# A change to a kernel

A Trainium2 kernel in raw Bass. Each change is traced through the code before it is run; then its result is given, and at the end why.

## The inputs

From the reference program:

~~~python
D_MODEL = 1024
BATCH = 1
SEQ = 1024
DEPTH = 2
CHUNK = 64
Q_BLOCK = 128
HEAD_DIM = 64
ROT_DIM = HEAD_DIM // 4
ROPE_THETA = 500000.0
EPS = 1e-6
N_FOX_HEADS = 8
N_DSA_HEADS = 8
N_IDX_HEADS = 8
IDX_DIM = 64
TOPK_MAX = 256
FOX_W = N_FOX_HEADS * HEAD_DIM
DSA_W = N_DSA_HEADS * HEAD_DIM
EVEN_SIZES = (FOX_W, FOX_W, FOX_W, N_FOX_HEADS,
              DSA_W, HEAD_DIM, HEAD_DIM,
              N_IDX_HEADS * IDX_DIM, IDX_DIM, N_IDX_HEADS)
EVEN_IN = FOX_W * 3 + N_FOX_HEADS + DSA_W + 2 * HEAD_DIM + N_IDX_HEADS * IDX_DIM + IDX_DIM + N_IDX_HEADS
EVEN_MIX = FOX_W + DSA_W
N_SWA_HEADS = 16
N_SWA_KV = 2
WINDOW = 128
WINDOW_CHUNKS = WINDOW // CHUNK
ODD_SIZES = (N_SWA_HEADS * HEAD_DIM, N_SWA_KV * HEAD_DIM, N_SWA_KV * HEAD_DIM)
ODD_IN = N_SWA_HEADS * HEAD_DIM + 2 * N_SWA_KV * HEAD_DIM
ODD_MIX = N_SWA_HEADS * HEAD_DIM
D_FF = 2816
CONV_W = 3
N_EVEN = (DEPTH + 1) // 2
N_ODD = DEPTH // 2
kernel_name = 'hybrid_fox_dsa_swa_convffn'
F32 = jnp.float32
def setup_inputs(seed: int = 0) -> dict:
    key = jax.random.key(seed)
    ks = jax.random.split(key, 16)
    n = jax.random.normal
    x = n(ks[0], (BATCH, SEQ, D_MODEL), F32)
    positions = (jax.random.randint(ks[1], (BATCH, 1), 0, 4096)
                 + jnp.arange(SEQ)[None, :]).astype(jnp.int32)
    norm_gains = 1.0 + 0.05 * n(ks[2], (DEPTH, 4, D_MODEL), F32)
    even_w_in = n(ks[3], (N_EVEN, D_MODEL, EVEN_IN), F32) * D_MODEL ** -0.5
    even_b_forget = 3.0 + 0.5 * n(ks[4], (N_EVEN, N_FOX_HEADS), F32)
    even_w_out = n(ks[5], (N_EVEN, EVEN_MIX, D_MODEL), F32) * EVEN_MIX ** -0.5
    odd_w_qkv = n(ks[6], (N_ODD, D_MODEL, ODD_IN), F32) * D_MODEL ** -0.5
    odd_sinks = 0.5 * n(ks[7], (N_ODD, N_SWA_HEADS), F32)
    odd_w_out = n(ks[8], (N_ODD, ODD_MIX, D_MODEL), F32) * ODD_MIX ** -0.5
    ffn_w_in = n(ks[9], (DEPTH, D_MODEL, 2 * D_FF), F32) * D_MODEL ** -0.5
    ffn_conv_w = n(ks[10], (DEPTH, CONV_W, 2 * D_FF), F32) * CONV_W ** -0.5
    ffn_conv_b = 0.01 * n(ks[11], (DEPTH, 2 * D_FF), F32)
    ffn_w_out = n(ks[12], (DEPTH, D_FF, D_MODEL), F32) * D_FF ** -0.5
    return {'x': x, 'positions': positions, 'norm_gains': norm_gains,
            'even_w_in': even_w_in, 'even_b_forget': even_b_forget, 'even_w_out': even_w_out,
            'odd_w_qkv': odd_w_qkv, 'odd_sinks': odd_sinks, 'odd_w_out': odd_w_out,
            'ffn_w_in': ffn_w_in, 'ffn_conv_w': ffn_conv_w, 'ffn_conv_b': ffn_conv_b,
            'ffn_w_out': ffn_w_out}
def setup_inputs(seed=0):
    import zlib
    import numpy as np
    out = dict(_drawn_inputs(seed))
    spreads = {}
    factors = {'odd_sinks': 8.0, 'ffn_conv_b': 4.343}
    for name, (base, spread) in spreads.items():
        noise = np.random.default_rng([zlib.crc32(name.encode()), seed]).standard_normal(out[name].shape)
        drawn = base * np.exp(spread * noise) if base else spread * noise
        out[name] = __import__('jax').numpy.asarray(drawn.astype(out[name].dtype))
    for name, factor in factors.items():
        out[name] = (out[name] * factor).astype(out[name].dtype)
    return out
~~~

## The kernel

This version passes the check below. Parts that the changes do not touch are left out, as marked.

~~~python
from contextlib import ExitStack
from itertools import accumulate
import numpy as np
import concourse.bass as bass
from concourse import mybir
F32 = mybir.dt.float32
F32R = mybir.dt.float32r
BF16 = mybir.dt.bfloat16
I32 = mybir.dt.int32
U32 = mybir.dt.uint32
ALU = mybir.AluOpType
ACT = mybir.ActivationFunctionType
AX = mybir.AxisListType
P = 128
T = 1024
D = 1024
KT = D // P
TB = T // P
HALF = 512
HD = 64
CHUNK = 64
# ... lines 22 to 25 left out
NH = 8
# ... lines 27 to 33 left out
K_ID, K_TRI, K_SWA, K_DSA1, K_CHUNK = 0, 128, 256, 512, 640
K_FREQ, K_EPS, K_ONE, K_NROW, K_BIT, K_END = 768, 769, 770, 771, 780, 812
def constants():
# ... lines 37 to 42 left out
    kk = np.arange(2 * P)[None, :] // CHUNK - 2
# ... lines 44 to 56 left out
class Stage:
    used = []
    def __init__(self, nc, name):
        self.nc, self.name, self.ctx = nc, name, ExitStack()
    def __enter__(self):
        return self
    def __exit__(self, *a):
        return self.ctx.__exit__(*a)
    def sb(self, name, shape, dt=F32, side="left"):
        return self.ctx.enter_context(self.nc.sbuf_tensor(f"{self.name}_{name}", shape, dt, side=side))
    def ps(self, name, shape):
        return self.ctx.enter_context(self.nc.psum_tensor(f"{self.name}_{name}", shape, F32))
    def sem(self, name):
        Stage.used.append(self.nc.alloc_semaphore(f"{self.name}_{name}"))
        return Stage.used[-1]
    @staticmethod
    def recycle(nc):
        nc.clear_and_free_semaphores(Stage.used)
        nc.all_engine_barrier()
        Stage.used = []
class Halves:
    def __init__(self, hi, lo):
        self.hi, self.lo = hi, lo
# ... lines 80 to 88 left out
def halves(r):
    return slice(HD * r, HD * r + HD), slice(HD * (1 - r), HD * (1 - r) + HD)
# ... lines 91 to 99 left out
def swap_halves(sp, dst, src, landed):
    for base in (0, HD):
        for r in range(2):
            to, of = base + ROT // 2 * r, base + ROT // 2 * (1 - r)
            sp.dma_start(dst[to:to + ROT // 2, :], src[of:of + ROT // 2, :]).then_inc(landed, 16)
def in_order(text):
    return [(w.rstrip("0123456789"), int(w[len(w.rstrip("0123456789")):])) for w in text.split()]
LAST_STEPS = in_order(
    "step0 corner0 step1 corner1 first0 step2 mix0 first1 step3 add0 step4 corner2 second0 step5 mix1 first2 step6 scale0 step7 add1 "
# ... lines 109 to 116 stand in the diff
    FV_AT = (2, 3, 0, 1)
    EARLY = 2
    def __init__(self, st, w):
        self.raw = [st.sb(f"raw{s}", [P, KT, P], side="right") for s in range(2)]
        self.w_hi, self.w_lo = st.sb("w_hi", [P, 4, KT, P], F32R, side="right"), st.sb("w_lo", [P, 4, KT, P], F32R, side="right")
        self.prod = [st.ps(f"prod{s}", [P, T]) for s in range(2)]
# ... lines 123 to 126 left out
    def pieces(self, n):
        if n == self.N_KEY:
            return [(C_IK, HD, 0), (C_DK, HD, HD)]
        if n == self.N_MISC:
            return [(C_FLOG, 32, 0), (C_IW - 24, 32, 32), (C_DV, HD, HD)]
# ... lines 132 to 139 left out
        for c, width, to in self.pieces(n):
# ... lines 141 to 151 left out
    def first_half(self, pe, n, k, act):
        out = self.prod[n][:, 0:HALF]
# ... lines 154 to 156 left out
def setup_stage(nc, block, g, x, positions, norm_gains, conv_w, conv_b, b_forget, consts, gain, act, fw):
    with Stage(nc, "setup") as st:
# ... lines 159 to 161 left out
        grow = st.sb("grow", [P, D])
# ... lines 163 to 167 left out
        ps = [st.ps(f"ps{i}", [P, KT, P]) for i in range(2)]
        pt = fw.prod[1][:, HALF:T]
        const_in, x_in, small_in, pos_in = st.sem("const_in"), [st.sem(f"x_in{b}") for b in range(TB)], st.sem("small_in"), st.sem("pos_in")
        gain_in = st.sem("gain_in")
# ... lines 172 to 177 left out
        def _(sp):
            xv = x[0].rearrange("(b p) d -> p b d", p=P)
            for b in range(TB):
                sp.dma_start(xin[:, b, :], xv[:, b, :]).then_inc(x_in[b], 16)
                if b == 0:
                    sp.dma_start(g.const[:], consts).then_inc(const_in, 16)
# ... lines 184 to 196 left out
            sp.wait_ge(turns_out, 48)
            sp.wait_ge(plain, 2)
            for r in (0, ROT // 2, HD, HD + ROT // 2):
                sp.dma_start(g.sin[r:r + ROT // 2, :], g.turn_dram[0 if r % HD else 2]).then_inc(fw.turns_in, 16)
# ... lines 201 to 211 stand in the diff
            def root(b):
                sc.wait_ge(x_in[b], 16)
                if b:
                    sc.wait_ge(sq_done, b)
                sc.activation(junk[:], xin[:, b, :], ACT.Square, accum_out=ss[:, b:b + 1]).then_inc(sq_done, 1)
                sc.wait_ge(sq_done, b + 1)
                sc.activation(std[:, b:b + 1], ss[:, b:b + 1], ACT.Sqrt, bias=g.const[:, K_EPS:K_EPS + 1],
                              scale=1.0 / D).then_inc(std_done, 1)
            sc.wait_ge(const_in, 16)
            sc.activation(warm[:], g.const[:, K_ONE:K_ONE + 1], ACT.Sqrt)
# ... lines 222 to 237 left out
        def _(pe):
            pe.wait_ge(const_in, 16)
            ident = g.const[:, K_ID:K_ID + P]
            for b in range(TB):
# ... lines 242 to 244 left out
                for k in range(KT):
                    mm = pe.transpose(ps[b % 2][:, k, :], h[:, b % 2, k * P:(k + 1) * P], ident)
# ... lines 247 to 260 left out
        def _(dve):
            steps = [0]
            def link(ins):
                steps[0] += 1
                ins.then_inc(ang_step, 1)
                dve.wait_ge(ang_step, steps[0])
# ... lines 267 to 291 left out
            dve.wait_ge(gain_in, 16)
# ... lines 293 to 321 left out
def even_front_stage(nc, block, g, fw, act, fqk, dq, fv, kk, dv, iw, isc, packs, select, rounds, pre, heads):
    N_KEY, N_MISC, N_IQ, N_FQK, N_DQ, N_FV = fw.N_KEY, fw.N_MISC, fw.N_IQ, fw.N_FQK, fw.N_DQ, fw.N_FV
    ROPED = [N_KEY] + [N_IQ + i for i in range(4)] + [N_DQ + i for i in range(4)]
    BLOCKS = range(2, TB)
    NB = len(BLOCKS)
    steps = [(h, b) for h in range(NH) for b in BLOCKS]
# ... lines 328 to 344 left out
    with Stage(nc, "front") as st:
# ... lines 346 to 376 left out
        def _(sp):
# ... lines 378 to 401 left out
            sp.dma_start(pre.negc[0][:], g.negc_dram[0:1, :].partition_broadcast(P)).then_inc(pre_bias, 16)
        @block.scalar
        def _(sc):
            def hi(n):
                fw.hi(sc, n)
            def take(n):
# ... lines 408 to 410 left out
                if n == N_FQK + 1:
                    sc.wait_ge(summed, len(steps))
                if n == N_FQK + 2:
                    sc.wait_ge(dots_done, len(steps))
                if n == N_FQK + 4:
                    sc.wait_ge(stored, 16)
                if n == N_FQK + 6:
                    sc.wait_ge(summed, len(steps))
# ... lines 419 to 436 left out
            for r in range(2):
                sc.activation(k_hi[HD * r:HD * r + HD, :], kk[0:HD, :], ACT.Copy).then_inc(key_hi, 1)
# ... lines 439 to 444 left out
            sc.activation(forget, forget, ACT.Ln, bias=g.const[0:NH, K_ONE:K_ONE + 1]).then_inc(forget_exp, 1)
# ... lines 446 to 457 left out
            def pre_pack(b):
# ... lines 459 to 461 left out
                if b < 2:
                    pack_hi(sc, pre.q[h], heads[h][0], h % 2).then_inc(pre_hi, 1)
                elif b == 2:
                    sc.activation(pre.mask_id[:], ident, ACT.Copy).then_inc(pre_hi, 1)
                    sc.activation(pre.mask[:], g.const[:, K_TRI:K_TRI + P], ACT.Copy).then_inc(pre_hi, 1)
                elif b <= 6:
                    own, other = halves(h % 2)
                    if b < 6:
                        sc.activation(pre.k_hi[h][own if b % 2 else other, :], heads[h][2][own, :], ACT.Copy).then_inc(pre_hi, 1)
# ... lines 471 to 480 left out
            for b in range(TB):
                sc.wait_ge(ones_set, b + 2)
                sc.wait_ge(fv_done, b + 1)
                sc.activation(fv[:, b, :, 0:HD], fv_ps(b).rearrange("p (h d) -> p h d", h=NH), ACT.Copy).then_inc(fv_taken, 1)
# ... lines 485 to 492 left out
        def _(pool):
            pool.wait_ge(fw.act_ready, TB)
            pool.memset(rot_in_fqk, 0.0).then_inc(cleared, 1)
            pool.memset(dv[:, :, HD:VW], 1.0).then_inc(ones_set, 1)
            for n in [*range(2, BY_DVE[0]), *range(BY_DVE[-1] + 1, fw.N_ALL)]:
# ... lines 498 to 500 left out
                if n == N_DQ:
                    pool.wait_ge(dots_done, len(steps))
                    pool.memset(rot_in_fv, 0.0).then_inc(cleared, 1)
            def set_ones(b):
                pool.wait_ge(rope_done, ROPED.index(N_DQ) + 1 + min(3, (NH * VW * (b + 1) - 1) // T))
                pool.memset(fv[:, b, :, HD:VW], 1.0).then_inc(ones_set, 1)
            def pre_query(h, r):
                pool.wait_ge(pre_hi, h + 1)
                pool.wait_ge(select.minus_ready, r + 1)
                pack_lo(pool, pre.q[h], heads[h][0], h % 2).then_inc(pre_lo, 1)
            def pre_keys(h, i, r):
                own = halves(h % 2)[0]
                pool.wait_ge(pre_hi, 2 * h + 5)
                pool.wait_ge(select.minus_ready, r + 1)
# ... lines 515 to 615 left out
        def _(dve):
# ... lines 617 to 633 left out
            def take_misc():
                v = bank("turn", N_MISC)[:].rearrange("p (b c) -> p b c", b=TB)
                dve.wait_ge(misc_turned, 1)
                dve.tensor_copy(dv[:, :, 0:HD], v[:, :, HD:P]).then_inc(misc_taken, 1)
                dve.tensor_scalar(iw[:], v[:, :, HD - NH:HD], float(NH ** -0.5), None, ALU.mult).then_inc(misc_taken, 1)
# ... lines 639 to 666 left out
            for r in range(2):
                dve.wait_ge(key_hi, r + 1)
                dve.tensor_tensor(k_lo[HD * r:HD * r + HD, :], kk[0:HD, :], k_hi[0:HD, :].bitcast(F32), ALU.subtract).then_inc(key_lo, 1)
# ... lines 670 to 691 left out
            dve.wait_ge(summed, len(steps))
# ... lines 693 to 703 left out
    pre.hi_done, pre.lo_done, pre.bias_in, pre.fv_done, pre.fv_taken = pre_hi, pre_lo, pre_bias, fv_done, fv_taken
FIRST_ROPED = 13
SIGNS_BY_TILE = (0, 2, 4, 6, 8, 10, 12, 14, 16, 18, 20)
EARLY_ROUNDS = 26
KB = 1024
class OddFront:
# ... lines 710 to 712 left out
    PAIRS, ROWS = 4, 8
# ... lines 714 to 719 left out
    def __init__(self, nc, g, st, base, act, new_act, w, sinks, early, w_mix, mix_rows, x_src, x_mid, gains, ps, stats, x_in, x_out, gain_in,
# ... lines 721 to 723 left out
        self.x_src, self.x_mid, self.gains, self.ps = x_src, x_mid, gains, ps
        self.x_in, self.x_out, self.gain_in = x_in, x_out, gain_in
# ... lines 726 to 767 left out
        self.S, self.TR = ([ps[i][:, HALF * h:HALF * h + HALF] for h in range(2)] for i in (0, 1))
        self.O, self.U, self.Y = ps[2][:, 0:HALF], ps[2][:, HALF:T], ps[3]
# ... lines 770 to 777 left out
        self.T_ready, self.copied, self.O_ready, self.den_ready, self.inv_ready, self.O_taken = (
            st.sem(x) for x in ("T_ready", "copied", "O_ready", "den_ready", "inv_ready", "O_taken"))
# ... lines 780 to 821 left out
    def sync(self, sp, load_up):
# ... lines 823 to 832 left out
        for n in range(self.EARLY, self.N_ALL):
# ... lines 834 to 837 left out
            if n == self.EARLY + 1:
                sp.dma_start(self.sink[:].rearrange("p i s -> p (i s)"), self.sinks.partition_broadcast(P)).then_inc(self.sink_in, 16)
# ... lines 840 to 842 left out
        for k in range(KT):
            for i, r in enumerate(self.mix_rows(k)):
                sp.dma_start(self.mraw[k][HD * i:HD * i + HD, :], self.w_mix[r:r + HD, :]).then_inc(self.m_in[k], 16)
        sp.wait_ge(self.q_lo, 32)
        sp.wait_ge(self.v_turned, 2)
        sp.dma_start(self.g1[:], self.gains[0].partition_broadcast(P)).then_inc(self.gain_in, 16)
        sp.dma_start(self.g2[:], self.gains[1].partition_broadcast(P)).then_inc(self.gain_in, 16)
# ... lines 850 to 860 left out
    def scalar(self, sc, split_w):
# ... lines 862 to 873 left out
        def pack_keys():
            sc.wait_ge(self.rope_done, 1)
            for kv in range(2):
                for r in range(2):
                    sc.activation(self.k_hi[kv][HD * r:HD * r + HD, :], self.dest(N_KEY)[HD * kv:HD * kv + HD, :], ACT.Copy).then_inc(self.key_hi, 1)
# ... lines 879 to 893 left out
        def copy(n):
# ... lines 895 to 898 left out
            sc.activation(self.pT[n % 2][0:nk].rearrange("p a b -> p (a b)"), self.TR[n % 2][0:nk, :], ACT.Copy).then_inc(self.copied, 1)
# ... lines 900 to 979 left out
    def gpsimd(self, pool):
# ... lines 981 to 986 left out
        pool.memset(self.v_even[:, :, :, HD:VW], 1.0).then_inc(self.ones_set, 1)
        pool.memset(self.v_odd[:, :, :, HD:VW], 1.0).then_inc(self.ones_set, 1)
# ... lines 989 to 1013 left out
    def tensor(self, pe):
# ... lines 1015 to 1066 left out
        def values(n):
# ... lines 1068 to 1073 left out
            if n >= 1:
                pe.wait_ge(self.O_taken, n)
# ... lines 1076 to 1105 left out
    def turn_parts(self, pe, n):
        ident = self.g.const[:, K_ID:K_ID + P]
        for kind, i in self.slot_uses(n):
# ... lines 1109 to 1115 left out
            if kind == "o":
                pe.wait_ge(self.O_taken, 4 * b + 2 * half + 2)
# ... lines 1118 to 1127 left out
    def vector(self, dve, up_lo):
# ... lines 1129 to 1164 left out
        def normalise(n):
# ... lines 1166 to 1170 left out
            dve.tensor_tensor(one(self.den), sums[:, :, HD:VW], one(self.es), ALU.add).then_inc(self.den_ready, 1)
# ... lines 1172 to 1176 left out
            dve.tensor_tensor(self.o[:, c % 2, 4 * kv:4 * kv + 4, :], sums[:, :, 0:HD], one(self.inv).to_broadcast([P, self.PAIRS, HD]),
                              ALU.mult).then_inc(self.O_taken, 1)
# ... lines 1179 to 1189 left out
        def first(b):
            if b == 0:
                dve.wait_ge(self.gain_in, 32)
# ... lines 1193 to 1228 left out
        for i, v in enumerate((self.v_even, self.v_odd)):
            blocks = TB - i
            dve.wait_ge(self.v_turned, i + 1)
            dve.tensor_copy(v[:, :, :, 0:HD], self.aux[i][:, 0:blocks * P].rearrange("p (b h d) -> p b h d", b=blocks, h=2)).then_inc(self.v_taken, 1)
# ... lines 1233 to 1256 left out
class Selection:
    ROUNDS = 31
    ORDER = (7, 2, 6, 3, 5, 4)
    BLOCKS = range(2, TB)
# ... lines 1261 to 1399 left out
    def late_chores(self, rounds):
        return 7 * rounds + 8 + self.nb + 1 + 6 * self.nb
    def chore_work(self, i, rounds):
        if i < 7 * rounds:
            k = i % 7
            return 200 + WIDTH[self.ORDER[k]] if k < 6 else 750
        i -= 7 * rounds
# ... lines 1407 to 1413 left out
    def late_chore(self, dve, i, rounds):
        r, k = divmod(i, 7)
        if r < rounds:
            if k < 6:
                self.count_candidate(dve, self.ORDER[k])
            else:
                self.decide(dve, self.ROUNDS - rounds + r, self.need)
        elif i < 7 * rounds + 8:
            self.next_number(dve, i - 7 * rounds)
        elif i <= 7 * rounds + 8 + self.nb:
            self.restore(dve, i - 7 * rounds - 8)
        else:
            b, k = divmod(i - 7 * rounds - 9 - self.nb, 6)
            self.finish(dve, b + 2, k)
class EarlyHeads:
    def __init__(self, nc, k_at, q_at, bias_at):
        def at(nm, shape, dt, offset):
            return nc.alloc_sbuf_tensor_at(f"pre_{nm}", shape, dt, offset=offset)
        self.k_hi = [at(f"k_hi{i}", [P, T], F32R, k_at + 4 * KB * i) for i in range(2)]
        self.k_lo = [at(f"k_lo{i}", [P, T], F32R, k_at + 4 * KB * (2 + i)) for i in range(2)]
        self.q = [at(f"q{i}", [P, T], F32R, q_at + 4 * KB * i) for i in range(2)]
        self.negc = [at(f"negc{i}", [P, T], F32, bias_at + 4 * KB * i) for i in range(2)]
# ... lines 1436 to 1442 stand in the diff
    last = [j - 1 for j in first[1:]] + [NPARTS - 1]
    RING, TURNS, AHEAD, EXP_AHEAD, NP, ROWS, GRP = 4, 2, 6, 4, 6, 8, 4
    BEHIND, PT = 2, 4
    HEADS = len(heads)
    FOX_PARTS = first[TB * NH]
    KEYS_AFTER = 4
    fox = lambda n: steps[n]["h"] < NH
# ... lines 1450 to 1458 stand in the diff
        rs = st.sb("rs", [P, ROWS])
        st.sb("q_room", [P, (pre.q_end - nc.sbuf_base) // 4])
        q, k_hi, k_lo, negc, mask_id, mask = pre.q, list(pre.k_hi), list(pre.k_lo), pre.negc, pre.mask_id, pre.mask
        k_hi.append(st.sb("k_hi2", [P, T], F32R))
        assert nc.sbuf_base <= pre.bias_at
        k_lo.append(nc.alloc_sbuf_tensor_at("mix_k_lo2", [P, T], F32R, offset=spare[0]))
        select.rank, select.eq = (nc.alloc_sbuf_tensor_at(f"mix_{x}", [P, T], F32, offset=at) for x, at in zip(("rank", "eq"), spare[1:]))
        S_ready, S_taken, exp_done, T_ready = (st.sem(x) for x in ("S_ready", "S_taken", "exp_done", "T_ready"))
        copied_act, copied_dve, summed, rs_ready, O_taken = (st.sem(x) for x in ("copied_act", "copied_dve", "summed", "rs_ready", "O_taken"))
# ... lines 1468 to 1471 left out
        chores = select.late_chores(rounds)
        CHORE_PARTS = first[TB * NH + TB - 1]
        spare_time = list(accumulate(4 * (e - c) + 20 if j >= AHEAD + BEHIND else 0 for j, (n, c, e) in enumerate(parts[:CHORE_PARTS])))
        work = [0] + list(accumulate(select.chore_work(i, rounds) for i in range(chores)))
        due = [sum(w * spare_time[-1] < work[-1] * t for w in work[:-1]) for t in spare_time]
        for b in range(2, TB):
            at = first[TB * NH + b] - 1
            due[at] = max(due[at], chores - 6 * (TB - 1 - b))
        due = list(accumulate(due, max))
        def key_slot(h):
            return h % 2 if h < NH else 2
        def bias(n, c, e):
            return negc[steps[n]["h"] % 2][:, c:e] if fox(n) else steps[n]["bias"][:, c:e]
        def pack_head_hi(act, h, what):
            x, r, k = heads[h]
# ... lines 1487 to 1495 left out
        def pack_sparse_keys(act, r):
            act.activation(k_hi[2][HD * r:HD * r + HD, :], dsa_keys, ACT.Copy).then_inc(key_hi, 1)
        def pack_head_lo(engine, h):
            x, r, k = heads[h]
            if h >= 3:
                engine.wait_ge(lo_packed, h - 2)
            if h < NH:
# ... lines 1503 to 1516 left out
        for h in range(2, HEADS):
            begin = first[TB * (h - 1)] - AHEAD + 1
            for i, what in enumerate(("own", "other", "query") if h < NH else ("query",)):
# ... lines 1520 to 1529 left out
        def _(sp):
            sp.wait_ge(pre.fv_done, TB)
            for h in range(1, NH):
                if h >= 2:
                    sp.wait_ge(S_taken, last[TB * (h - 1) - 1] + 1)
                sp.dma_start(negc[h % 2][:], g.negc_dram[h:h + 1, :].partition_broadcast(P)).then_inc(negc_in[h % 2], 16)
        @block.gpsimd
        def _(pool):
            own, other = halves(1)
            pool.wait_ge(pre.lo_done, 5)
            pool.wait_ge(first_other, 1)
            for c in range(0, T, T // 4):
                w = slice(c, c + T // 4)
                lo = pool.tensor_tensor(k_lo[1][other, w], heads[1][2][own, w], k_hi[1][own, w].bitcast(F32), ALU.subtract)
            lo.then_inc(first_other, 1)
            for h in range(2, HEADS):
                pack_head_lo(pool, h)
                if h == KEYS_AFTER:
                    pool.wait_ge(key_hi, 2)
                    for r in range(2):
                        pool.tensor_tensor(k_lo[2][HD * r:HD * r + HD, :], dsa_keys, k_hi[2][HD:P, :].bitcast(F32), ALU.subtract).then_inc(key_lo, 1)
            pool.wait_ge(lo_packed, HEADS - 2)
        @block.tensor
        def _(pe):
            def scores(j):
                n, c, e = parts[j]
                h, b, ks = steps[n]["h"], steps[n]["b"], key_slot(steps[n]["h"])
                if j == first[TB * h] and h < 2:
                    pe.wait_ge(pre.hi_done, h + 6)
                    pe.wait_ge(pre.lo_done, h + 4)
# ... lines 1560 to 1565 left out
                if j >= RING:
                    pe.wait_ge(S_taken, j - RING + 1)
                out, queries = S[j % RING][:, 0:e - c], q[h % 2][:, b * P:(b + 1) * P]
                pe.matmul(out, queries, k_hi[ks][:, c:e], start=True, stop=False)
                if fox(n) and e == steps[n]["nk"]:
                    pe.matmul(S[j % RING][:, e - c - P:e - c], mask_id[:], mask[:], start=False, stop=False)
                pe.matmul(out, queries, k_lo[ks][:, c:e], start=False, stop=True).then_inc(S_ready, 1)
            def turn(j):
                n, c, e = parts[j]
                pe.wait_ge(exp_done, n + 1)
                if j >= TURNS:
                    wait_copied(pe, j - TURNS)
                for k in range(c, e, P):
                    mm = pe.transpose(TR[j % TURNS][:, k - c:k - c + P], prob[:, n % NP, k:k + P], g.const[:, K_ID:K_ID + P])
                mm.then_inc(T_ready, 1)
            def values(j):
                n, c, e = parts[j]
                grp, i = divmod(n, GRP)
                wait_copied(pe, j)
                if i == 0 and c == 0 and grp >= 2:
                    pe.wait_ge(O_taken, grp - 1)
                for k in range(c, e, P):
                    mm = pe.matmul(O[grp % 2][:, i * VW:(i + 1) * VW], pT[:, j % PT, k - c:k - c + P], steps[n]["v"](k // P),
                                   start=k == 0, stop=k + P == steps[n]["nk"])
# ... lines 1590 to 1592 left out
            pe.wait_ge(pre.fv_taken, TB)
            for j in range(NPARTS + BEHIND):
                if j + AHEAD < NPARTS:
                    scores(j + AHEAD)
                if j < NPARTS:
# ... lines 1598 to 1603 stand in the diff
                nk = steps[n]["nk"]
                act.wait_ge(S_taken, last[n] + 1)
                act.activation(prob[:, n % NP, 0:nk], prob[:, n % NP, 0:nk], ACT.Exp,
                               bias=low[:, n % ROWS, last[n] - first[n]:last[n] - first[n] + 1], scale=-1.0).then_inc(exp_done, 1)
            def copy(j):
# ... lines 1609 to 1612 left out
                act.activation(pT[:, j % PT, 0:e - c], TR[j % TURNS][:, 0:e - c], ACT.Copy).then_inc(copied_act, 1)
            done = 0
            for j in range(NPARTS):
                if j == 2:
                    own, other = halves(1)
                    act.activation(k_hi[1][other, :], heads[1][2][own, :], ACT.Copy).then_inc(first_other, 1)
# ... lines 1619 to 1630 left out
        def _(dve):
            def bias_max(j):
# ... lines 1633 to 1637 left out
                if fox(n) and n % TB == 0 and n:
                    dve.wait_ge(negc_in[steps[n]["h"] % 2], 16 * ((steps[n]["h"] + 1) // 2))
                if i:
                    dve.wait_ge(S_taken, j)
                elif TB * NH + 2 <= n < TB * NH + TB:
                    select.settle(dve)
                dve.tensor_tensor_reduce(prob[:, n % NP, c:e], S[j % RING][:, 0:e - c], bias(n, c, e), -0.125,
                                         low[:, n % ROWS, i - 1:i] if i else BIG, ALU.add, ALU.min,
                                         low[:, n % ROWS, i:i + 1]).then_inc(S_taken, 1)
            def copy(j):
# ... lines 1648 to 1651 left out
                dve.tensor_copy(pT[:, j % PT, 0:e - c], TR[j % TURNS][:, 0:e - c]).then_inc(copied_dve, 1)
            def normalise(grp):
                x, r = steps[grp * GRP], grp * GRP % ROWS
                dve.wait_ge(summed, last[grp * GRP + GRP - 1] + 1)
                sums = O[grp % 2][:, 0:GRP * VW].rearrange("p (s c) -> p s c", c=VW)
                inv = rs[:, r:r + GRP].rearrange("p (s c) -> p s c", c=1)
                dve.reciprocal(inv, sums[:, :, HD:HD + 1]).then_inc(rs_ready, 1)
                dve.wait_ge(rs_ready, grp + 1)
                dve.tensor_tensor(x["o"][:, x["b"]:x["b"] + GRP, x["col"]:x["col"] + HD], sums[:, :, 0:HD],
                                  inv.to_broadcast([P, GRP, HD]), ALU.mult).then_inc(O_taken, 1)
            dve.wait_ge(pre.bias_in, 16)
            groups = chore = 0
            for j in range(NPARTS + AHEAD + BEHIND + 1):
                if j < NPARTS:
# ... lines 1666 to 1674 left out
            dve.wait_ge(O_taken, N // GRP)
# ... lines 1676 to 1680 left out
def trunk_stage(nc, g, name, layer, act, w_mix, mix_rows, w_in, w_out, gains, x_src, x_mid, x_dst, onward, ps, odd_mixer=None, ahead=None, heads=None):
# ... lines 1682 to 1684 left out
    NP = 7 * NS
    A11, S2, S1, S3, A12, S4, A22 = range(7)
    DT = FT // 2
# ... lines 1688 to 1700 left out
    if odd_mixer:
        G, SMALL, RING, Y, RAW = base, base + 90 * KB, base + 90 * KB + 512, base + 114 * KB + 512, base + 122 * KB + 512
        odd_input, act = act, act_halves(nc, "odd_act", base + 130 * KB + 512)
    else:
        RING, RAW, Y, G = base, base + 24 * KB, base + 32 * KB, base + 40 * KB
        SMALL = base + 128 * KB
# ... lines 1707 to 1752 left out
    s4_lo, s4_hi = (at(f"s4_{x}", [P, DT, HALF], F32R, G + a * KB) for a, x in ((0, "lo"), (44, "hi")))
    wt = at("wt", [P, DT, HALF], F32, R)
    c2 = at("c2", [P, TB // 2, D], F32, R + 32 * KB)
    c11 = at("c11", [P, TB // 2, HALF], F32, Y)
# ... lines 1757 to 1763 left out
    H = [slice(h * HALF, (h + 1) * HALF) for h in range(2)]
# ... lines 1765 to 1770 left out
    ident = g.const[:, K_ID:K_ID + P]
    with Stage(nc, name) as st:
        st.sb("arena", [P, (194 * KB + 512 if odd_mixer else 129 * KB) // 4])
        raw_in = [st.sem(f"raw_in{i}") for i in range(2 if odd_mixer else 4)]
        gain_in = [st.sem(f"gain_in{i}") for i in range(2)]
# ... lines 1776 to 1804 left out
        odd = odd_mixer and OddFront(nc, g, st, base, odd_input, act, *odd_mixer, w_mix, mix_rows, x_src, x_mid, gains, ps,
                                     ([ss1, ss2], [std1, std2], [inv1, inv2]), x_in, x_out, gain_in[0],
                                     sq1, iv1, sq2, iv2, mixed, summed, h_ready)
        FIRST_STEPS = in_order("heads0 heads1 mix0 mix1 heads2 heads3 mix2 heads4 heads5 mix3 heads6 heads7 mix4 mix5 mix6 mix7")
        heads_bank = lambda b: ps[2 + b % 2].rearrange("p (k c) -> p k c", k=KT)
        last_in = lambda n, ring: n + (NP - 1 - n) // ring * ring
        slot_free = lambda u: last_in(2 + u, NW) + 1
        MIXES = 0 if odd else TB
        if ahead:
            next_in, next_hi, next_lo = [st.sem(f"next_in{i}") for i in range(2)], st.sem("next_hi"), st.sem("next_lo")
# ... lines 1815 to 1821 stand in the diff
        def out_bank(p, b):
            return ps_bank(out_bank_index(p, b))
        def turn_bank(i):
            return ps_bank(TURN_AT[i])
        def wait_turn_bank(eng, i):
# ... lines 1827 to 1857 left out
        for q in range(-1, steps_of(P3)):
            early = {P7: "t3", P6: "t2", P4: "t4", P5: "t1"}.get((q + 1) // DT)
            late = {P1: "s3", P7: "s2", P6: "s1", P4: "s4"}.get(q // DT)
            for kind, j in ((early, (q + 1) % DT), (late, q % DT)):
# ... lines 1862 to 1884 left out
        with nc.Block() as block:
            @block.sync
            def _(sp):
                def load_gains(i, norm, first, second):
                    sp.dma_start(norm.g1[:], first.partition_broadcast(P)).then_inc(gain_in[i], 16)
                    if second is not None:
                        sp.dma_start(norm.g2[:], second.partition_broadcast(P)).then_inc(gain_in[i], 16)
# ... lines 1892 to 1900 left out
                def load_up(u):
                    if u >= 2:
                        sp.wait_ge(up_lo, u - 1)
                    elif odd:
                        sp.wait_ge(odd.O_taken, odd.NG)
# ... lines 1906 to 2018 left out
                for n in range(TB + 4, 2 * TB):
                    for i in range(2 if ahead and n == TB + 4 else 0):
                        w, columns = ahead
                        sp.wait_ge(step_done, steps_of(P3) + WHOLE)
                        sp.dma_start(next_raw[i][:], w.rearrange("(k p) c -> p k c", p=P)[:, :, columns[i]:columns[i] + P]).then_inc(next_in[i], 16)
                    load_x(n)
            @block.scalar
            def _(sc):
# ... lines 2027 to 2238 left out
                for what, b in LAST_STEPS:
# ... lines 2240 to 2249 left out
                    elif what == "next" and ahead:
                        sc.wait_ge(next_in[b], 16)
                        sc.wait_ge(step_done, steps_of(P3) + WHOLE)
                        sc.activation(next_w[0][b][:], next_raw[b][:], ACT.Copy).then_inc(next_hi, 1)
# ... lines 2254 to 2256 left out
            def _(pool):
# ... lines 2258 to 2284 left out
                for q in range(BY_POOL):
                    pool.wait_ge(a_hi, q + 1)
                    pool.tensor_tensor(a_slot(q)[1], a_source(q), a_slot(q)[0].bitcast(F32), ALU.subtract).then_inc(a_lo, 1)
                    pool.wait_ge(b_hi, q + 1)
# ... lines 2289 to 2295 stand in the diff
                    pe.wait_ge(h_ready, n + 1)
                    for k in range(KT):
                        mm = pe.transpose(dst[:, k * P:(k + 1) * P], n_mid.h[n % 2][:, k * P:(k + 1) * P], ident)
                    mm.then_inc(turned, 1)
                def up_half(u, h, between=None):
                    for k in range(KT):
                        if between is not None and k == KT // 2:
                            between()
                        mm = three_passes(pe, [ps[u % 4][:, H[h]]], whi[u % 3][:, k, :], wlo[u % 3][:, k, :],
                                          [act.hi[h][:, k, :]], [act.lo[h][:, k, :]], k == 0, k == KT - 1)
                    return mm
                def up_tile(u):
# ... lines 2308 to 2314 left out
                    for k in range(KT):
                        mm = three_passes(pe, [ps[u % 4][:, h] for h in H], whi[u % 3][:, k, :], wlo[u % 3][:, k, :],
# ... lines 2317 to 2371 left out
                            pe.wait_ge(o11_done, i + 1)
                        for k in range(4):
                            c = (4 * (i % 2) + k) * P
                            mm = pe.transpose(turn_bank(i)[:, k * P:(k + 1) * P], out_h_of(b)[:, c:c + P], ident)
                        mm.then_inc(out_turned, 1)
# ... lines 2377 to 2383 stand in the diff
                def mix_block(b, ks):
                    for k in ks:
                        if b == 0:
                            pe.wait_ge(mlo_done, k + 1)
                        mm = three_passes(pe, [ps[b % 2][:, h] for h in H], act.block(act.hi, b)[:, k, :], act.block(act.lo, b)[:, k, :],
                                          [mhi[:, k, h] for h in H], [mlo[:, k, h] for h in H], k == 0, k == KT - 1)
                    return mm
                def mix_blocks():
# ... lines 2392 to 2401 left out
                    for b in range(2, TB):
# ... lines 2403 to 2405 left out
                        if b == 2:
                            pe.wait_ge(o_lo, TB)
                            turn(0, ps[2])
                        if b == 3:
                            turn(1, ps[3])
                        if b >= 3:
                            pe.wait_ge(lo_done, b - 2)
                            turn(b - 1, ps[2 + (b - 1) % 2])
# ... lines 2414 to 2419 left out
                    turn(TB - 1, ps[2 + (TB - 1) % 2])
# ... lines 2421 to 2424 left out
                if odd:
# ... lines 2426 to 2435 left out
                    pe.wait_ge(odd.O_taken, odd.NG)
# ... lines 2437 to 2460 left out
                for i in range(2 if ahead else 0):
                    pe.wait_ge(next_lo, i + 1)
# ... lines 2463 to 2475 left out
            def _(dve):
                def mix(n, src):
                    if n == 0:
                        dve.wait_ge(gain_in[0], 32)
# ... lines 2480 to 2635 left out
                def out_mix(b):
                    n = TB + b
                    if b == 0:
                        dve.wait_ge(gain_in[1], 32 if onward else 16)
# ... lines 2640 to 2762 left out
    return next_w if ahead else None
def build(nc, x, positions, norm_gains, even_w_in, even_b_forget, even_w_out, odd_w_qkv, odd_sinks, odd_w_out,
# ... lines 2765 to 2767 left out
    Stage.used = []
    g = G()
    with Stage(nc, "main") as st:
        g.const = st.sb("const", [P, K_END])
# ... lines 2772 to 2774 left out
        g.bf = st.sb("bf", [NH, 16])
        g.negc_dram = nc.dram_tensor("negc_dram", [NH, T], F32).ap()
# ... lines 2777 to 2780 left out
        const, TRI, CH = g.const, K_TRI, K_CHUNK
        row = lambda l, n: norm_gains[l, n:n + 1, :]
        def halves_of(scope, side):
            return Halves(*([scope.sb(f"{p}{h}", [P, KT, HALF], F32R, side=side) for h in range(2)] for p in ("hi", "lo")))
        o = Stage(nc, "o")
        bias = Stage(nc, "sel")
        isc = bias.sb("isc", [P, PACK[-1] + WIDTH[-1]], side="right")
        select = Selection(bias, g, isc)
        eh = Stage(nc, "e_h")
        act = halves_of(eh, "right")
        act_at = nc.sbuf_top
        wring = Stage(nc, "wring")
        fw = FrontWeights(wring, even_w_in[0])
        with nc.Block() as block:
            setup_stage(nc, block, g, x, positions, norm_gains, ffn_conv_w, ffn_conv_b, even_b_forget, consts, row(0, 0), act, fw)
            with Stage(nc, "even") as ev:
                fv_at = -(-nc.sbuf_base // 32) * 32
                fv = ev.sb("fv", [P, TB, NH, VW])
                fqk_at = -(-nc.sbuf_base // 32) * 32
                fqk = ev.sb("fqk", [P, 8, T])
                dq = ev.sb("dq", [P, 4, T])
                kk = ev.sb("kk", [P, T])
                dv = ev.sb("dv", [P, TB, VW])
                iw = ev.sb("iw", [P, TB, NH])
                pack_at = [fv_at + 4096 * i for i in range(4)] + [fqk_at + 4096 * i for i in (2, 3)]
                k_hi, k_lo, *qp = [nc.alloc_sbuf_tensor_at(f"even_{nm}", [P, T], F32R, offset=at)
                                   for nm, at in zip(("ik_hi", "ik_lo", "q0", "q1", "q2", "q3"), pack_at)]
                early = EARLY_ROUNDS
                heads = [(fqk[:, h // 2, :], h % 2, fqk[:, 4 + h // 2, :]) for h in range(NH)]
                heads += [(dq[:, h // 2, :], h % 2, None) for h in range(NH)]
                pre = EarlyHeads(nc, act_at + 48 * KB, act_at - 8 * KB, act_at + 16 * KB)
# ... lines 2812 to 2817 stand in the diff
                steps = [dict(h=h, b=b, nk=(b + 1) * P, col=h * HD, o=o_fox, v=lambda kt, h=h: fv[:, kt, h, :])
# ... lines 2819 to 2833 stand in the diff
        trunk_stage(nc, g, "l1", 1, act, odd_w_out[0], lambda k: [HD * (4 * (k // 2) + k % 2), HD * (4 * (k // 2) + 2 + k % 2)], ffn_w_in, ffn_w_out, (row(1, 1), row(1, 2), row(1, 3), None),
                        x_odd, x_mid, out[0], False, ps, odd_mixer=(odd_w_qkv[0], odd_sinks, early))
        trunk_ps.__exit__(None, None, None)
_INS = ['x', 'positions', 'norm_gains', 'even_w_in', 'even_b_forget', 'even_w_out', 'odd_w_qkv', 'odd_sinks',
        'odd_w_out', 'ffn_w_in', 'ffn_conv_w', 'ffn_conv_b', 'ffn_w_out']
# ... lines 2839 to 2848 left out
~~~

## The check

Each version is built for the chip and then run in the instruction-level simulator with its race detector on. The run must end, and the outputs must be finite and agree with the reference within bounds. A version can fail by a data race, a semaphore race, a deadlock, NaN or inf, wrong values, a read of memory that it has not written, or a refusal by the build. The simulator fills memory that was never written with NaN and refuses most reads of bytes that still belong to an earlier tile.

## Change 1, to the kernel above

~~~diff
--- before.py
+++ after.py
@@ -109,8 +109,8 @@
     "step8 corner3 second1 step9 mix2 first3 step10 scale1 "
     "step11 left0 left1 step12 left2 add2 square0 square1 step13 left3 second2 mix3 square2 step14 add3 step15 square3 second3 scale2 bias0 "
     "step16 step17 step18 scale3 step19 step20 step21 "
-    "split0 first4 mix4 split1 next0 add4 second4 scale4 first5 mix5 split2 next1 add5 second5 scale5 first6 mix6 split3 add6 second6 scale6 "
-    "first7 mix7 split4 add7 second7 scale7 split5 split6 split7")
+    "split0 first4 mix4 split1 next0 add4 first5 mix5 split2 second4 scale4 next1 add5 first6 mix6 split3 second5 scale5 add6 "
+    "first7 split4 second6 mix7 scale6 add7 split5 second7 scale7 split6 split7")
 class FrontWeights:
     N_KEY, N_MISC, N_IQ, N_FQK, N_DQ, N_FV = 0, 1, 2, 6, 14, 18
     N_ALL = N_FV + 4
@@ -201,11 +201,11 @@
                 sp.dma_start(g.cos[r:r + ROT // 2, :], g.turn_dram[1]).then_inc(fw.turns_in, 16)
         @block.scalar
         def _(sc):
+            sc.dma_start(grow[:], gain.partition_broadcast(P)).then_inc(gain_in, 16)
             sc.dma_start(freq[:], consts[:, K_FREQ:K_FREQ + 2]).then_inc(pos_in, 16)
             chunks = positions.rearrange("a (c q) -> (a c) q", q=P // 2)
             for f in range(ROT // 2):
                 sc.dma_start(pos_i[ROT * f:ROT * f + ROT, :], chunks).then_inc(pos_in, 16)
-            sc.dma_start(grow[:], gain.partition_broadcast(P)).then_inc(gain_in, 16)
             def hi(b):
                 sc.wait_ge(turned, b + 1)
                 sc.activation(act.block(act.hi, b), ps[b % 2][:], ACT.Copy).then_inc(hi_done, 1)
@@ -1436,7 +1436,7 @@
         self.mask_id, self.mask = (at(x, [P, P], F32R, bias_at + 8 * KB + 4 * P * i) for i, x in enumerate(("mask_id", "mask")))
         self.q_at, self.q_end = q_at, q_at + 8 * KB
         self.bias_at = bias_at
-def causal_stage(nc, block, g, heads, dsa_keys, spare, steps, select, rounds, pre):
+def causal_stage(nc, block, g, ps, heads, dsa_keys, spare, steps, select, rounds, pre):
     parts = [(n, c, min(x["nk"], c + HALF)) for n, x in enumerate(steps) for c in range(0, x["nk"], HALF)]
     N, NPARTS = len(steps), len(parts)
     first = [next(j for j, p in enumerate(parts) if p[0] == n) for n in range(N)]
@@ -1450,9 +1450,8 @@
     by_dve = [not fox(n) and c > 0 for n, c, e in parts]
     dve_upto = [sum(by_dve[:j + 1]) for j in range(NPARTS)]
     with Stage(nc, "mix") as st:
-        TR = [st.ps(f"TR{s}", [P, HALF]) for s in range(TURNS)]
-        O = [st.ps(f"O{s}", [P, 512]) for s in range(2)]
-        S = [st.ps(f"S{s}", [P, HALF]) for s in range(RING)]
+        banks = [x[:, c:c + HALF] for x in ps for c in (0, HALF)]
+        TR, O, S = banks[0:TURNS], banks[TURNS:TURNS + 2], banks[TURNS + 2:TURNS + 2 + RING]
         prob = st.sb("prob", [P, NP, T])
         pT = st.sb("probT", [P, PT, HALF])
         low = st.sb("low", [P, ROWS, 2])
@@ -1598,6 +1597,11 @@
                     turn(j)
                 if j >= BEHIND:
                     values(j - BEHIND)
+            pe.wait_ge(S_taken, NPARTS)
+            pe.wait_ge(O_taken, TB * NH // GRP)
+            for b in range(2):
+                for k in range(HALF // P):
+                    pe.transpose(S[2 * b][:, k * P:(k + 1) * P], steps[0]["o"][:, b, k * P:(k + 1) * P], g.const[:, K_ID:K_ID + P])
         @block.scalar
         def _(act):
             def exp(n):
@@ -1815,7 +1819,7 @@
             next_raw = [at(f"next_raw{i}", [P, KT, P], F32, unit(2 + i)) for i in range(2)]
             next_w = [[at(f"next_{part}{i}", [P, KT, P], F32R, unit(u + j)) for i, u in enumerate((0, 4))] for j, part in enumerate(("hi", "lo"))]
         Y_AT, X_AT = (5, 6, 7, 0), (2, 1, 3, 4)
-        TURN_IN = [(0, 2), (0, 7), (1, 5)]
+        TURN_IN = [(0, 2), (1, 1), (1, 6)]
         TURN_AT = [5, 6, 7, 0] + [5, 6, 7] * 4
         def ps_bank(i):
             return ps[i // 2][:, H[i % 2]]
@@ -2289,7 +2293,9 @@
                     pool.tensor_tensor(b_slot(q)[1], b_source(q), b_slot(q)[0].bitcast(F32), ALU.subtract).then_inc(b_lo, 1)
                 for i in range(2 if ahead else 0):
                     pool.wait_ge(next_hi, i + 1)
-                    pool.tensor_tensor(next_w[1][i][:], next_raw[i][:], next_w[0][i][:].bitcast(F32), ALU.subtract).then_inc(next_lo, 1)
+                    for k in range(0, KT, 2):
+                        lo = pool.tensor_tensor(next_w[1][i][:, k:k + 2], next_raw[i][:, k:k + 2], next_w[0][i][:, k:k + 2].bitcast(F32), ALU.subtract)
+                    lo.then_inc(next_lo, 1)
             @block.tensor
             def _(pe):
                 def turn(n, dst):
@@ -2377,7 +2383,7 @@
                 def turn_heads(b):
                     if b >= 2:
                         pe.wait_ge(o_lo, b - 1)
-                    for k in range(KT):
+                    for k in range(HALF // P if b < 2 else 0, KT):
                         part, c = heads[k * P // HALF], k * P % HALF
                         mm = pe.transpose(heads_bank(b)[:, k, :], part[:, b, c:c + P], ident)
                     mm.then_inc(o_turned, 1)
@@ -2812,6 +2818,8 @@
                 even_front_stage(nc, block, g, fw, act, fqk, dq, fv, kk, dv, iw, isc, (qp, k_hi, k_lo), select, early, pre, heads)
                 wring.__exit__(None, None, None)
                 eh.__exit__(None, None, None)
+                trunk_ps = Stage(nc, "trunk")
+                ps = [trunk_ps.ps(f"ps{i}", [P, T]) for i in range(4)]
                 o_dsa, o_fox = (o.sb(x, [P, TB, D // 2], side="right") for x in ("o_dsa", "o_fox"))
                 dsa_bias = lambda b: (const[:, K_CHUNK:K_CHUNK + P] if b == 0 else const[:, K_DSA1:K_DSA1 + 2 * P] if b == 1
                                       else isc[:, packed(b)])
@@ -2819,15 +2827,13 @@
                          for h in range(NH) for b in range(TB)]
                 steps += [dict(h=NH + h, b=b, nk=(b + 1) * P, col=h * HD, o=o_dsa, v=lambda kt: dv[:, kt, :], bias=dsa_bias(b))
                           for h in range(NH) for b in range(TB)]
-                causal_stage(nc, block, g, heads, kk[HD:P, :], [fqk_at + 4 * KB * i for i in (1, 0, 4)], steps, select, select.ROUNDS - early, pre)
+                causal_stage(nc, block, g, ps, heads, kk[HD:P, :], [fqk_at + 4 * KB * i for i in (1, 0, 4)], steps, select, select.ROUNDS - early, pre)
         with Stage(nc, "rest") as rs:
             act = act_halves(nc, "rest", -(-nc.sbuf_base // 32) * 32)
             rs.sb("act", [P, 16 * KT * P])
             o.__exit__(None, None, None)
             bias.__exit__(None, None, None)
             Stage.recycle(nc)
-            trunk_ps = Stage(nc, "trunk")
-            ps = [trunk_ps.ps(f"ps{i}", [P, T]) for i in range(4)]
             early = trunk_stage(nc, g, "l0", 0, act, even_w_out[0], lambda k: [P * k], ffn_w_in, ffn_w_out, (row(0, 1), row(0, 2), row(0, 3), row(1, 0)),
                         x[0], x_mid, x_odd, True, ps, ahead=(odd_w_qkv[0], OddFront.COLUMN), heads=(o_fox, o_dsa))
             Stage.recycle(nc)
~~~

### Trace

1. Hunks in order.
- `LAST_STEPS`: the tail is reordered; `second`/`scale` of blocks 4 to 7 move later. It is printed as walked by ScalarE in `trunk_stage`.
- Setup: the `grow` DMA (`gain_in`) moves to the front of ScalarE's queue.
- `causal_stage` takes `ps`; `TR`, `O`, `S` become halves of four `[P, T]` PSUM tensors.
- PE tail of `causal_stage`: waits on `S_taken` and `O_taken`, then 8 transposes from `o_fox` into `S[0]` and `S[2]`, with no increment.
- `TURN_IN`: new pairs.
- Pool: the `next_w` lo subtract becomes four instructions, `next_lo` on the last.
- `turn_heads`: k starts at 4 for b < 2.
- `build`: `trunk_ps` is allocated inside stage "even", before `causal_stage`.

2. PSUM space and lifetime. Four `[P, 1024]` fp32 tensors take 4 KiB each, 16 KiB, all eight banks. The old `TR`, `O`, `S` took 2 + 2 + 4 = 8 banks at the same point, so everything else in PSUM is already free there: `fw.prod` goes with `wring.__exit__`, the front stage's banks with its `with`. `trunk_ps` holds PSUM only; every printed allocation of `ev`, `o`, `bias` and `rs` is SBUF, so no PSUM release crosses it, and `trunk_ps.__exit__` stays at the end of `build`.

3. Bank map. `banks` = [ps0 low, ps0 high, ps1 low, ps1 high, ps2 low, ps2 high, ps3 low, ps3 high]. `TR` = banks 0, 1; `O` = 2, 3; `S` = 4 to 7. The old allocation order `TR`, `O`, `S` gave the same sequence, each 512 fp32 wide, so each name still owns one whole bank and inherits the front stage's banks in the same order. Slices such as `S[j % RING][:, 0:e - c]` and `O[grp % 2][:, 0:GRP * VW].rearrange(...)` now apply to an access pattern; `OddFront` builds `self.S`, `self.O` from the same kind of `ps[i][:, ...]` slice. Matmul outputs stay within 512 columns.

4. Do the early transposes land where `turn_heads` expects? `heads_bank(b)` is `ps[2 + b % 2]` viewed as `[P, 8, 128]`.
- b = 0: `S[0]` = ps2 columns 0 to 511; k = 0 writes 0:128, k = 3 writes 384:512. That is `heads_bank(0)[:, k, :]`.
- b = 1: `S[2]` = bank 6 = ps3 columns 0 to 511 = `heads_bank(1)[:, 0:4, :]`.
- Source: `steps[0]["o"]` is `o_fox`; the old loop took `heads[k * P // HALF]` = `heads[0]` = `o_fox` for k < 4, columns `k * P`. Same bytes.
- `turn_heads(0)` and `(1)` now run k = 4 to 7 from `o_dsa` into banks 5 and 7; `mm` is defined and increments `o_turned`. For b = 2 and b = 7, k runs 0 to 7 as before.
The operands are fp32 SBUF in, fp32 PSUM out, with the identity from `g.const`, the form of `turn`.

5. Is the source finished? `normalise(grp)` writes `x["o"][:, x["b"]:x["b"] + GRP, col:col + HD]` and increments `O_taken` once. N = 128 steps, 32 groups; groups 0 to 15 are the 64 fox steps. Blocks 0 and 1 are written by groups 0, 2, ..., 14, one per head, columns 0:64 up to 448:512. `TB * NH // GRP` = 16, so `pe.wait_ge(O_taken, 16)` covers all of them. One engine increments `O_taken`, by 1, on the writing instruction. PE has also passed `pe.wait_ge(O_taken, grp - 1)` = 30 at group 31, so the new wait cannot block.

6. Are the destination banks free? Parts per head: nk = 128 to 512 give one part, 640 to 1024 give two, 4 + 8 = 12; NPARTS = 192. The last users are part 188 for `S[0]` and part 190 for `S[2]`. `bias_max(j)` reads `S[j % RING]` and increments `S_taken` once per part, under `if j < NPARTS`, so it reaches 192. `pe.wait_ge(S_taken, NPARTS)` puts every VectorE read of banks 4 and 6 before the transposes. What can still run alongside is `normalise(31)` on `O[1]`, bank 3, a different bank. Against PE's own earlier score matmuls, the Trainium skill, "PSUM — Partial Sum Buffer", states that matmuls start and complete in program order.

7. The transposes carry no increment. Who reads them, and what orders the read? The reader is the trunk's split, released by `o_turned`, which sits on the last transpose of `turn_heads(b)`, later in the same PE stream. By the completion order of step 6, that increment fires after the early transposes have landed. `Stage.recycle(nc)` with `all_engine_barrier()` also lies between the two stages. The same order protects `o_fox`: any later reuse that waited on `o_turned` for the old reads now follows the early reads as well.

8. Does the data survive the later transposes? Those go to banks 5 and 7, not 4 and 6. Even within one bank, the same skill page says `first_mm` clears status bits and not data, and nothing accumulates onto these columns. Does anything overwrite ps2 or ps3 first? `FIRST_STEPS` opens with "heads0 heads1"; `mix_block` writes `ps[b % 2]`; `turn(0, ps[2])` comes at b = 2 of `mix_blocks`, and `turn_heads(2)` waits `o_lo >= 1`. The writer and the reader use one name, `trunk_ps0..3`'s `ps[2]`, `ps[3]`, so no bytes are read under another tensor. The PE lines that call `turn_heads` are left out. In layer 1 `heads` is None, so the shortened loop is not reachable there.

9. `LAST_STEPS`. Per-kind order must hold because waits count. Both strings contain split0 to 7, first, mix, add, second, scale 4 to 7 and next0, next1, each ascending. Per block:
- 4: first4, mix4, add4, second4, scale4; split4 afterwards.
- 5: add5, then second5, scale5, later split5.
- 6: add6, split4, second6, mix7, scale6, split6.
- 7: first7, mix7, add7, second7, scale7, split7.
The new crossings are first5 and mix5 before second4 and scale4, and likewise for 6 and 7. The unchanged head already has this shape: "first1 ... add0 ... second0 ... mix1 first2 ... scale0". Its per-block chain is kept everywhere, so no step waits on a later step of its own block. Buffer-slot waits of these bodies are left out.

10. Setup. `grow` is written by one DMA and read after `dve.wait_ge(gain_in, 16)`. `gain_in` has one printed incrementer and `pos_in` counts are unchanged, so issue position alters no count.

11. Pool split. k = 0, 2, 4, 6 cover `[:, 0:2]` to `[:, 6:8]`, disjoint. All four follow `pool.wait_ge(next_hi, i + 1)`. The increment is on the last one only. The Trainium skill, "GPSIMD Engine Reference", warns that consecutive Pool instructions are no barrier between cores; here each core keeps its own 16 partitions, takes instructions in turn, and no instruction reads another's output. Completion of the fourth needs all eight cores, each past the first three. The passing code's `lo.then_inc(first_other, 1)` rests on that same property. `next_lo` still ends at 2 for `pe.wait_ge(next_lo, i + 1)`.

12. `TURN_IN`. Three pairs become (0, 2), (1, 1), (1, 6), still ascending, indices below 8. The lines that consume it, and its interplay with `wait_turn_bank`, are left out.

13. Weighing. No printed line shows a fault. The riskiest new access is the PE write into banks 4 and 6, closed by `pe.wait_ge(S_taken, NPARTS)`, with its read closed by `mm.then_inc(o_turned, 1)` in `turn_heads`. The residual risk is a deadlock or race from `TURN_IN` or `LAST_STEPS`, whose consumers are not printed. The forecast is a pass.

Verdict before the run: it passes the check (chance of passing: 77 in 100).

### Result

The version passed the check. It also gave the right result on a Trainium2 chip.

## Why change 1 passed

A near version read memory that it had not written, or went out of bounds:

~~~text
RuntimeError: Attempt to read data for psum tensor trunk_ps2 (id: 17) accessed memory that's potentially conflicting with
  - mix_S0 (line 68, 
~~~

From that version to this one:

~~~diff
--- before.py
+++ after.py
@@ -1437,5 +1437,5 @@
         self.q_at, self.q_end = q_at, q_at + 8 * KB
         self.bias_at = bias_at
-def causal_stage(nc, block, g, heads, dsa_keys, spare, steps, select, rounds, pre):
+def causal_stage(nc, block, g, ps, heads, dsa_keys, spare, steps, select, rounds, pre):
     parts = [(n, c, min(x["nk"], c + HALF)) for n, x in enumerate(steps) for c in range(0, x["nk"], HALF)]
     N, NPARTS = len(steps), len(parts)
@@ -1451,7 +1451,6 @@
     dve_upto = [sum(by_dve[:j + 1]) for j in range(NPARTS)]
     with Stage(nc, "mix") as st:
-        TR = [st.ps(f"TR{s}", [P, HALF]) for s in range(TURNS)]
-        O = [st.ps(f"O{s}", [P, 512]) for s in range(2)]
-        S = [st.ps(f"S{s}", [P, HALF]) for s in range(RING)]
+        banks = [x[:, c:c + HALF] for x in ps for c in (0, HALF)]
+        TR, O, S = banks[0:TURNS], banks[TURNS:TURNS + 2], banks[TURNS + 2:TURNS + 2 + RING]
         prob = st.sb("prob", [P, NP, T])
         pT = st.sb("probT", [P, PT, HALF])
@@ -2820,4 +2819,6 @@
                 wring.__exit__(None, None, None)
                 eh.__exit__(None, None, None)
+                trunk_ps = Stage(nc, "trunk")
+                ps = [trunk_ps.ps(f"ps{i}", [P, T]) for i in range(4)]
                 o_dsa, o_fox = (o.sb(x, [P, TB, D // 2], side="right") for x in ("o_dsa", "o_fox"))
                 dsa_bias = lambda b: (const[:, K_CHUNK:K_CHUNK + P] if b == 0 else const[:, K_DSA1:K_DSA1 + 2 * P] if b == 1
@@ -2827,5 +2828,5 @@
                 steps += [dict(h=NH + h, b=b, nk=(b + 1) * P, col=h * HD, o=o_dsa, v=lambda kt: dv[:, kt, :], bias=dsa_bias(b))
                           for h in range(NH) for b in range(TB)]
-                causal_stage(nc, block, g, heads, kk[HD:P, :], [fqk_at + 4 * KB * i for i in (1, 0, 4)], steps, select, select.ROUNDS - early, pre)
+                causal_stage(nc, block, g, ps, heads, kk[HD:P, :], [fqk_at + 4 * KB * i for i in (1, 0, 4)], steps, select, select.ROUNDS - early, pre)
         with Stage(nc, "rest") as rs:
             act = act_halves(nc, "rest", -(-nc.sbuf_base // 32) * 32)
@@ -2834,6 +2835,4 @@
             bias.__exit__(None, None, None)
             Stage.recycle(nc)
-            trunk_ps = Stage(nc, "trunk")
-            ps = [trunk_ps.ps(f"ps{i}", [P, T]) for i in range(4)]
             early = trunk_stage(nc, g, "l0", 0, act, even_w_out[0], lambda k: [P * k], ffn_w_in, ffn_w_out, (row(0, 1), row(0, 2), row(0, 3), row(1, 0)),
                         x[0], x_mid, x_odd, True, ps, ahead=(odd_w_qkv[0], OddFront.COLUMN), heads=(o_fox, o_dsa))
~~~

The fragile place is data left in PSUM across a stage boundary. The eight early transposes fill columns 0 to 511 of `ps[2]` and `ps[3]`, and `for k in range(HALF // P if b < 2 else 0, KT)` no longer rewrites them. Writer and reader must therefore name one live tensor. `banks = [x[:, c:c + HALF] for x in ps for c in (0, HALF)]` does that: `S[0]` is `banks[4]`, the low half of `ps[2]`, and `S[2]` is `banks[6]`, the low half of `ps[3]`, with `trunk_ps` allocated before `causal_stage`.

The near version kept `S = [st.ps(f"S{s}", [P, HALF]) ...]` and allocated `trunk_ps` after `Stage.recycle(nc)`. The low half of `trunk_ps2` was last written as `mix_S0`, the pair in the message; the refused reader is likely the split of `heads_bank(0)`. Those lines also stood in the original kernel, where `for k in range(KT)` wrote all eight slices under the trunk's name first.

The deciding rule comes from the check and the message: most reads of bytes still belonging to an earlier tile are refused, as this one was. The Trainium skill, "PSUM — Partial Sum Buffer", says PSUM data persists even across kernels, so the chip might have returned the intended values; no chip run of that version is shown. `pe.wait_ge(S_taken, NPARTS)` keeps VectorE off both banks.

The trace in hindsight. The forecast was right. Step 8 decided it: "The writer and the reader use one name"; steps 4 and 6 recount correctly (banks 4 and 6, 192 parts). Step 13 ranked the `S_taken` wait above this.

Step 9 has three false claims. "likewise for 6 and 7": `mix7` follows `second6`. "The unchanged head already has this shape": there `mix1`, `mix2`, `mix3` each follow `second0`, `second1`, `second2`, so `mix5` before `second4` and `mix6` before `second5` were new. "The new crossings are" is not the full list: `split2`, `split3`, `split4` and `split5` now precede `second4`, `second5`, `second6` and `second7`, and likewise `scale4`, `scale5`, `scale6` and `scale7`, which they followed before, and `split4` now precedes `mix7`.

Steps 9 and 12, step 8's "not reachable" in layer 1, and step 6's list of what runs alongside rested on left-out lines. The pass settles the `TURN_IN` and `LAST_STEPS` doubts for the check; the chip run gave the right result separately.

To carry over. When work is moved ahead of a stage boundary and its result stays in PSUM, check that the early write and the later read go through the same live tensor, not two allocations that share a bank, and that the shortened later loop skips exactly the slices written early.
